# Sharing the one-hot gate rows of the dense-gate build between ScalarE and GpSimd, with reworked semaphores

A Trainium2 kernel in raw Bass, reviewed for correctness before it was run.

## The reference

~~~python
import math
import jax, jax.numpy as jnp
from jax import lax
import numpy as np
D_MODEL = 1024
BATCH = 1
SEQ = 256
DEPTH = 1
DEC_BATCH = 1
DEC_SEQ = 512
PAST_LEN = 128
GRID_W = 64
N_HEADS = 16
N_KV_HEADS = 4
HEAD_DIM = 64
ATTN_Q_WIDTH = N_HEADS * HEAD_DIM
ATTN_KV_WIDTH = N_KV_HEADS * HEAD_DIM
ROPE_THETA = 10000.0
Q_BLOCK = 128
SG_WIDTH = 1024
SG_GROUPS = 8
SG_GROUP_DIM = SG_WIDTH // SG_GROUPS
SG_CHUNK = 128
N_BRANCHES = 2
IN_SPLITS = (ATTN_Q_WIDTH,
             ATTN_Q_WIDTH + ATTN_KV_WIDTH,
             ATTN_Q_WIDTH + 2 * ATTN_KV_WIDTH,
             ATTN_Q_WIDTH + 2 * ATTN_KV_WIDTH + 2 * SG_WIDTH)
IN_WIDTH = ATTN_Q_WIDTH + 2 * ATTN_KV_WIDTH + 2 * SG_WIDTH + N_BRANCHES * D_MODEL
N_MEM = 256
XA_HEADS = 4
XA_HEAD_DIM = D_MODEL // XA_HEADS
PEER_HEADS = 8
PEER_N_KEYS = 128
PEER_N_EXPERTS = PEER_N_KEYS * PEER_N_KEYS
PEER_D_KEY = 256
PEER_HALF = PEER_D_KEY // 2
PEER_TOPK = 16
PEER_TOKEN_BLOCK = 128
EPS = 1e-6
kernel_name = 'hybrid_gqa_sgu_peer_encoder'
def rmsnorm(x, g):
    x32 = x.astype(jnp.float32)
    y = x32 * lax.rsqrt(jnp.mean(x32 * x32, axis=-1, keepdims=True) + EPS)
    return (y * g.astype(jnp.float32)).astype(x.dtype)
def axial_rope_tables(n_tokens):
    rows = n_tokens // GRID_W
    row_pos = jnp.repeat(jnp.arange(rows, dtype=jnp.float32), GRID_W)
    col_pos = jnp.tile(jnp.arange(GRID_W, dtype=jnp.float32), rows)
    n_freq = HEAD_DIM // 4
    inv_freq = ROPE_THETA ** (-jnp.arange(n_freq, dtype=jnp.float32) / n_freq)
    ang_r = row_pos[:, None] * inv_freq[None, :]
    ang_c = col_pos[:, None] * inv_freq[None, :]
    return jnp.cos(ang_r), jnp.sin(ang_r), jnp.cos(ang_c), jnp.sin(ang_c)
def _rotate(x, cos, sin):
    x1, x2 = jnp.split(x, 2, axis=-1)
    c = cos[None, :, None, :]
    s = sin[None, :, None, :]
    return jnp.concatenate([x1 * c - x2 * s, x2 * c + x1 * s], axis=-1)
def apply_axial_rope(x, cos_r, sin_r, cos_c, sin_c):
    x32 = x.astype(jnp.float32)
    xr, xc = jnp.split(x32, 2, axis=-1)
    out = jnp.concatenate([_rotate(xr, cos_r, sin_r), _rotate(xc, cos_c, sin_c)], axis=-1)
    return out.astype(x.dtype)
def block_attention(q, k, v):
    B, S = q.shape[0], q.shape[1]
    n_blk = S // Q_BLOCK
    grp = N_HEADS // N_KV_HEADS
    scale = 1.0 / math.sqrt(HEAD_DIM)
    qb = q.reshape(B, n_blk, Q_BLOCK, N_KV_HEADS, grp, HEAD_DIM).transpose(1, 0, 3, 4, 2, 5)
    def one_block(q_blk):
        s = jnp.einsum('bkgqd,bskd->bkgqs', q_blk, k).astype(jnp.float32) * scale
        p = jax.nn.softmax(s, axis=-1).astype(v.dtype)
        return jnp.einsum('bkgqs,bskd->bkgqd', p, v)
    o = lax.map(one_block, qb)
    return o.transpose(1, 0, 4, 2, 3, 5).reshape(B, S, ATTN_Q_WIDTH)
def spatial_gating(z, norm_g, w_s, b_s):
    B, S = z.shape[0], z.shape[1]
    u, v = jnp.split(z, 2, axis=-1)
    v = rmsnorm(v, norm_g)
    vc = v.reshape(B, S // SG_CHUNK, SG_CHUNK, SG_GROUPS, SG_GROUP_DIM)
    sv = jnp.einsum('gpq,bnqgc->bnpgc', w_s, vc) + b_s.T[:, :, None]
    return u * sv.reshape(B, S, SG_WIDTH)
def cross_attention(h, mem_n, wq, wkv, wo):
    B, S = h.shape[0], h.shape[1]
    M = mem_n.shape[1]
    q = (h @ wq).reshape(B, S, XA_HEADS, XA_HEAD_DIM)
    k, v = jnp.split(mem_n @ wkv, 2, axis=-1)
    k = k.reshape(B, M, XA_HEADS, XA_HEAD_DIM)
    v = v.reshape(B, M, XA_HEADS, XA_HEAD_DIM)
    s = jnp.einsum('bshd,bmhd->bhsm', q, k).astype(jnp.float32) * (1.0 / math.sqrt(XA_HEAD_DIM))
    p = jax.nn.softmax(s, axis=-1).astype(v.dtype)
    o = jnp.einsum('bhsm,bmhd->bshd', p, v).reshape(B, S, D_MODEL)
    return o @ wo
def peer_ffn(h, w_q, sub_k1, sub_k2, e_down, e_up):
    B, S, D = h.shape
    n_tok = B * S
    hb = h.reshape(n_tok // PEER_TOKEN_BLOCK, PEER_TOKEN_BLOCK, D)
    def one_block(xb):
        n = xb.shape[0]
        q = (xb @ w_q).reshape(n, PEER_HEADS, PEER_D_KEY)
        q1, q2 = jnp.split(q, 2, axis=-1)
        s1 = jnp.einsum('nhd,hkd->nhk', q1, sub_k1).astype(jnp.float32)
        s2 = jnp.einsum('nhd,hkd->nhk', q2, sub_k2).astype(jnp.float32)
        v1, i1 = lax.top_k(s1, PEER_TOPK)
        v2, i2 = lax.top_k(s2, PEER_TOPK)
        cand = (v1[..., :, None] + v2[..., None, :]).reshape(n, PEER_HEADS, PEER_TOPK * PEER_TOPK)
        top_s, top_c = lax.top_k(cand, PEER_TOPK)
        e1 = jnp.take_along_axis(i1, top_c // PEER_TOPK, axis=-1)
        e2 = jnp.take_along_axis(i2, top_c % PEER_TOPK, axis=-1)
        idx = e1 * PEER_N_KEYS + e2
        g = jax.nn.softmax(top_s, axis=-1).astype(xb.dtype)
        act = jax.nn.gelu(jnp.einsum('nhkd,nd->nhk', e_down[idx], xb))
        return jnp.einsum('nhk,nhkd->nd', g * act, e_up[idx])
    return lax.map(one_block, hb).reshape(B, S, D)
def encoder_layer(x, mem, norm_mix_g, w_in, q_norm_g, k_norm_g, sg_norm_g, sg_w, sg_b,
                  w_attn_o, w_sg_o, w_out, norm_xa_g, norm_mem_g, wq_xa, wkv_xa, wo_xa,
                  norm_ffn_g, w_peer_q, peer_k1, peer_k2, expert_down, expert_up):
    B, S = x.shape[0], x.shape[1]
    h = rmsnorm(x, norm_mix_g)
    proj = h @ w_in
    q, k, v, z_sg, gate_logits = jnp.split(proj, IN_SPLITS, axis=-1)
    q = rmsnorm(q.reshape(B, S, N_HEADS, HEAD_DIM), q_norm_g)
    k = rmsnorm(k.reshape(B, S, N_KV_HEADS, HEAD_DIM), k_norm_g)
    v = v.reshape(B, S, N_KV_HEADS, HEAD_DIM)
    cos_r, sin_r, cos_c, sin_c = axial_rope_tables(S)
    q = apply_axial_rope(q, cos_r, sin_r, cos_c, sin_c)
    k = apply_axial_rope(k, cos_r, sin_r, cos_c, sin_c)
    attn_branch = block_attention(q, k, v) @ w_attn_o
    sg_branch = spatial_gating(jax.nn.gelu(z_sg), sg_norm_g, sg_w, sg_b) @ w_sg_o
    g_attn, g_sg = jnp.split(jax.nn.sigmoid(gate_logits), N_BRANCHES, axis=-1)
    x = x + (g_attn * attn_branch + g_sg * sg_branch) @ w_out
    x = x + cross_attention(rmsnorm(x, norm_xa_g), rmsnorm(mem, norm_mem_g), wq_xa, wkv_xa, wo_xa)
    x = x + peer_ffn(rmsnorm(x, norm_ffn_g), w_peer_q, peer_k1, peer_k2, expert_down, expert_up)
    return x
def setup_inputs(seed: int = 0) -> dict:
    key = jax.random.key(seed)
    ks = jax.random.split(key, 32)
    f32 = jnp.float32
    def nrm(k, shape, scale):
        return jax.random.normal(k, shape, dtype=f32) * scale
    def gain(k, shape):
        return 1.0 + 0.02 * jax.random.normal(k, shape, dtype=f32)
    return {
        'x_prompt': nrm(ks[0], (BATCH, SEQ, D_MODEL), 1.0),
        'x_sample': nrm(ks[1], (DEC_BATCH, DEC_SEQ, D_MODEL), 1.0),
        'mem_prompt': nrm(ks[2], (BATCH, N_MEM, D_MODEL), 1.0),
        'mem_sample': nrm(ks[3], (DEC_BATCH, N_MEM, D_MODEL), 1.0),
        'norm_mix_g': gain(ks[4], (DEPTH, D_MODEL)),
        'w_in': nrm(ks[5], (DEPTH, D_MODEL, IN_WIDTH), D_MODEL ** -0.5),
        'q_norm_g': gain(ks[6], (DEPTH, HEAD_DIM)),
        'k_norm_g': gain(ks[7], (DEPTH, HEAD_DIM)),
        'sg_norm_g': gain(ks[8], (DEPTH, SG_WIDTH)),
        'sg_w': nrm(ks[9], (DEPTH, SG_GROUPS, SG_CHUNK, SG_CHUNK), 0.5 * SG_CHUNK ** -0.5),
        'sg_b': 1.0 + nrm(ks[10], (DEPTH, SG_GROUPS, SG_CHUNK), 0.1),
        'w_attn_o': nrm(ks[11], (DEPTH, ATTN_Q_WIDTH, D_MODEL), ATTN_Q_WIDTH ** -0.5),
        'w_sg_o': nrm(ks[12], (DEPTH, SG_WIDTH, D_MODEL), SG_WIDTH ** -0.5),
        'w_out': nrm(ks[13], (DEPTH, D_MODEL, D_MODEL), D_MODEL ** -0.5),
        'norm_xa_g': gain(ks[14], (DEPTH, D_MODEL)),
        'norm_mem_g': gain(ks[15], (DEPTH, D_MODEL)),
        'wq_xa': nrm(ks[16], (DEPTH, D_MODEL, D_MODEL), D_MODEL ** -0.5),
        'wkv_xa': nrm(ks[17], (DEPTH, D_MODEL, 2 * D_MODEL), D_MODEL ** -0.5),
        'wo_xa': nrm(ks[18], (DEPTH, D_MODEL, D_MODEL), D_MODEL ** -0.5),
        'norm_ffn_g': gain(ks[19], (DEPTH, D_MODEL)),
        'w_peer_q': nrm(ks[20], (DEPTH, D_MODEL, PEER_HEADS * PEER_D_KEY), D_MODEL ** -0.5),
        'peer_k1': nrm(ks[21], (DEPTH, PEER_HEADS, PEER_N_KEYS, PEER_HALF), PEER_HALF ** -0.5),
        'peer_k2': nrm(ks[22], (DEPTH, PEER_HEADS, PEER_N_KEYS, PEER_HALF), PEER_HALF ** -0.5),
        'expert_down': nrm(ks[23], (DEPTH, PEER_N_EXPERTS, D_MODEL), D_MODEL ** -0.5),
        'expert_up': nrm(ks[24], (DEPTH, PEER_N_EXPERTS, D_MODEL), 0.5),
        'final_norm_g': gain(ks[25], (D_MODEL,)),
    }
def reference(x_prompt, x_sample, mem_prompt, mem_sample, norm_mix_g, w_in, q_norm_g, k_norm_g,
              sg_norm_g, sg_w, sg_b, w_attn_o, w_sg_o, w_out, norm_xa_g, norm_mem_g, wq_xa, wkv_xa,
              wo_xa, norm_ffn_g, w_peer_q, peer_k1, peer_k2, expert_down, expert_up, final_norm_g):
    xp = x_prompt
    xs = x_sample
    for l in range(DEPTH):
        params = (norm_mix_g[l], w_in[l], q_norm_g[l], k_norm_g[l], sg_norm_g[l], sg_w[l], sg_b[l],
                  w_attn_o[l], w_sg_o[l], w_out[l], norm_xa_g[l], norm_mem_g[l], wq_xa[l], wkv_xa[l],
                  wo_xa[l], norm_ffn_g[l], w_peer_q[l], peer_k1[l], peer_k2[l], expert_down[l],
                  expert_up[l])
        xp = encoder_layer(xp, mem_prompt, *params)
        xs = encoder_layer(xs, mem_sample, *params)
    y_prompt = rmsnorm(xp, final_norm_g)
    y_sample = rmsnorm(xs, final_norm_g)
    return (y_prompt, y_sample)
_drawn_inputs = setup_inputs
def setup_inputs(seed=0):
    import zlib
    import numpy as np
    out = dict(_drawn_inputs(seed))
    spreads = {}
    factors = {'q_norm_g': 5.885,
     'k_norm_g': 6.486,
     'sg_norm_g': 3.93,
     'norm_xa_g': 5.134,
     'norm_mem_g': 4.058,
     'final_norm_g': 7.861,
     'norm_ffn_g': 5.814}
    for name, (base, spread) in spreads.items():
        noise = np.random.default_rng([zlib.crc32(name.encode()), seed]).standard_normal(out[name].shape)
        drawn = base * np.exp(spread * noise) if base else spread * noise
        out[name] = __import__('jax').numpy.asarray(drawn.astype(out[name].dtype))
    for name, factor in factors.items():
        out[name] = (out[name] * factor).astype(out[name].dtype)
    return out
~~~

## The kernel before

This version passed the check below.

Parts that the change does not touch are left out, as marked.

~~~python
from contextlib import ExitStack
import numpy as np
import concourse.bass as bass
from concourse import mybir
F32 = mybir.dt.float32
F32R = mybir.dt.float32r
I32 = mybir.dt.int32
BF16 = mybir.dt.bfloat16
U32 = mybir.dt.uint32
ALU = mybir.AluOpType
ACT = mybir.ActivationFunctionType
AX_X = mybir.AxisListType.X
P = 128
D = 1024
KB = D // P
CH = 512
HK = KB // 2
SAMPLE, PROMPT = 512, 256
NT = (SAMPLE + PROMPT) // P
TOK = NT * P
NH, NKV, HD = 16, 4, 64
MEM = 256
XH, XD = 4, 256
NM = MEM // P
G_SG = 8
PH, NK, TOPK = 8, 128, 16
NE = PH * TOPK
EPS = 1e-6
LOWEST = -3.4e38
ND = 3
NG = NT - ND
DENSE = ND * P
BW = 4
BB = 2 * BW
NBODY = NK // BB
WT = 32
NPR = PROMPT // P * NE
RAW = 4
W_KV, W_Q, W_U, W_VS, W_GA, W_GS = 0, 1, 3, 5, 7, 9
W_AO, W_SO, W_OUT, W_XKV, W_XQ, W_XO, W_PQ, W_END = 11, 13, 15, 17, 21, 23, 25, 29
# ... lines 41 to 49 left out
PAIRED = [(cb // 2, (cb % 2) * 2 * P, cb % 2 == 0, cb, slice(0, 2 * P), 2 * (cb // 2) + 2) for cb in range(4)]
class Pool:
# ... lines 52 to 79 left out
    def sb(self, name, shape, dt=F32):
        return self.ctx.enter_context(self.nc.sbuf_tensor(Pool.unique(name), shape, dt))
    def sem(self, name):
        handle = self.nc.alloc_semaphore(name=Pool.unique(name))
        Pool.stage.append(handle)
        return handle
    def kept(self, name):
        return Pool.semaphores.enter_context(self.nc.semaphore(name))
class Rows:
    K = 6
# ... lines 90 to 112 left out
class Stream:
    KEPT = (*range(2, 12), *range(46, 58))
    def __init__(self, nc, ctx, wall):
# ... lines 116 to 120 left out
        self.rests = nc.dram_tensor("weight_rests", (len(self.KEPT), P, HK, CH), F32).ap()
# ... lines 122 to 133 left out
    def rest(self, sp, h):
        if self.is_loaded(h):
            sp.wait_ge(self.hi_done, h + 1)
            sp.wait_ge(self.lo_stored[h % 2], 16 * self.of_slot(2 * W_END - 1 - (h + 1) % 2, self.is_stored))
            sp.dma_start(self.lo[:, h % 2].bitcast(F32), self.rests[self.KEPT.index(h - 2 * W_END)]).then_inc(self.lo_loaded[h % 2], 16)
            return
        sp.wait_ge(self.lo_done, self.made(h))
        if self.is_stored(h):
            sp.dma_start(self.rests[self.KEPT.index(h)], self.lo[:, h % 2].bitcast(F32)).then_inc(self.lo_stored[h % 2], 16)
    def load(self, sp, first, end):
        for h in range(first, end):
# ... lines 145 to 318 left out
class Choice:
    HERE = 3
    WIDE = 4
    SPLIT = WIDE * TOPK
    NC = SPLIT + (TOPK - WIDE) * WIDE
    LOOK = 2 * 2 * TOPK
# ... lines 325 to 354 left out
    def link(self, dve, last):
        last.then_inc(self.chain, 1)
        self.links += 1
        dve.wait_ge(self.chain, self.links)
    def rank(self, dve, r, aside=lambda: None):
        NT, pos, shifted, part_b, start = self.NT, self.pos, self.shifted, self.part_b, self.start
# ... lines 361 to 393 left out
        if r >= 1:
# ... lines 395 to 406 left out
            if u == 0:
                dve.wait_ge(self.place_done, 1)
            if u >= 2:
                dve.wait_ge(self.looked_up, u - 1)
            dve.tensor_tensor(self.pick[:, u % 2], part_b[:].rearrange("p h s j -> p (h s j)").unsqueeze(1).broadcast_to(
                (P, TOPK, self.LOOK)), self.place[:], ALU.is_equal).then_inc(self.marked, 1)
            dve.wait_ge(self.marked, u + 1)
    def shift(self, dve):
        g = self.GATE.rearrange("p t (h j) -> p (t h) j", j=TOPK)
        self.link(dve, dve.tensor_copy(self.gsum[:], g[:, :, 0]))
        dve.tensor_tensor(g, g, self.gsum[:].unsqueeze(2).broadcast_to((P, self.NT * PH, TOPK)), ALU.subtract).then_inc(
            self.g_shift, 1)
    def soften(self, act):
        act.wait_ge(self.g_shift, 1)
        act.activation(self.GATE, self.GATE, ACT.Exp).then_inc(self.g_exp, 1)
    def finish(self, dve):
# ... lines 423 to 430 left out
        self.link(dve, dve.reciprocal(self.gsum[:], self.gsum[:]))
        dve.tensor_tensor(g, g, self.gsum[:].unsqueeze(2).broadcast_to((P, self.NT * PH, TOPK)), ALU.mult).then_inc(
            self.listed, 1)
    def look_up(self, pool, r):
# ... lines 435 to 463 left out
def mixer_inputs(nc, block, st, q, bg, x_in, T, Y, qT, kT, v_sb, lin, tr, A, U, GA, GS, stage, ident, gains, choice=None, norm=None, routed=None):
    NT, H = q.nt, q.h0
    Y = Y[:, q.t0:q.t0 + NT, :]
    Pool.next_stage()
    with ExitStack() as ctx:
# ... lines 469 to 479 left out
        STG = 3
        SOFTEN = 5
# ... lines 482 to 486 left out
        NQ = 3 * NT
        NALL = 11 * NT
        spills = [n for n in range(NQ, NALL) if not 5 * NT <= n < 7 * NT]
        SETS = 4 // NT
# ... lines 491 to 516 left out
        def _(pe):
# ... lines 518 to 522 left out
            def qk_turn(n):
                pe.wait_ge(roped, n + 1)
                if n >= 2:
                    pe.wait_ge(copied, n - 1)
                for b in range(4):
                    last = pe.transpose(tr[:, n % 2, b * P:(b + 1) * P], rope[:, n % 2, b * P:(b + 1) * P], ident[:])
# ... lines 529 to 534 left out
        def _(act):
# ... lines 536 to 545 left out
            def copy(n):
# ... lines 547 to 549 left out
                dst = (kT[:, :, t * P:(t + 1) * P] if c == 0 else
                       qT[:, 4 * (c - 1):4 * c, t * P:(t + 1) * P])
                act.activation(dst, src, ACT.Copy).then_inc(copied, 1)
            for c in range(11):
                if 1 <= c <= 3:
# ... lines 555 to 585 left out
        def _(dve):
# ... lines 587 to 591 left out
            if q.first:
                st.split_lo(dve, 1)
            dve.wait_ge(small_in, 64)
            dve.tensor_scalar(qg[:], qg[:], HD ** -0.5, None, ALU.mult).then_inc(table_done, 1)
            dve.wait_ge(table_done, 1)
# ... lines 597 to 680 left out
        def _(pool):
# ... lines 682 to 686 left out
            for dst, src in ((cos[:], A["cos"]),
                             (sin[:], A["sin"]), (qg[:], A["qg"].broadcast_to((P, HD))),
                             (kg[:], A["kg"].broadcast_to((P, HD)))):
                pool.dma_start(dst, src).then_inc(small_in, 16)
            if not q.first:
                for r in range(choice.HERE, choice.units + 1):
# ... lines 693 to 695 left out
        def projected(eng):
            eng.wait_ge(copied, NQ)
            eng.wait_ge(o.freed, NALL)
        def spills_done(eng):
# ... lines 700 to 702 left out
def attention(nc, block, tag, bg, T, ident, lin, tr, units, heads, outs, width_of, scores_of, crossed):
    with ExitStack() as ctx:
        m = Pool(nc, ctx)
        KMAX = max(width_of(u) for u in units)
# ... lines 707 to 712 left out
        N = len(units)
# ... lines 714 to 718 left out
        def _(pe):
# ... lines 720 to 727 left out
            def turn(u):
                pe.wait_ge(normed, u + 1)
                if u >= 3:
                    pe.wait_ge(copied, u - 2)
                for kb in range(width_of(units[u]) // P):
                    last = pe.transpose(lin[:, 3 + u % 3, kb * P:(kb + 1) * P],
                                        probs[:, u % 3, kb * P:(kb + 1) * P], ident[:])
                last.then_inc(turned, 1)
            def values(u):
                pe.wait_ge(copied, u + 1)
                h, t = head_of[units[u][:2]], units[u][2]
                for p in (p for p in outs if p["head"] == h):
# ... lines 740 to 756 left out
        def _(act):
# ... lines 758 to 764 left out
            def copy(u):
# ... lines 766 to 769 left out
                act.activation(pT[:, u % 3, 0:kbs, :],
                               lin[:, 3 + u % 3, 0:kbs * P].rearrange("p (k q) -> p k q", k=kbs),
                               ACT.Copy).then_inc(copied, 1)
            for step in range(N + 4):
                for n, p in enumerate(banks):
# ... lines 775 to 814 left out
def self_attention(nc, block, q, bg, T, qT, kT, v_sb, ident, lin, tr, projected):
    with ExitStack() as ctx:
# ... lines 817 to 829 left out
        def _(pe):
# ... lines 831 to 843 left out
            def turn(p):
                for e in range(2):
                    pe.wait_ge(normed, 2 * p + e + 1)
                    if p >= 1:
                        pe.wait_ge(copied, 2 * p - 1 + e)
                    for kb in range(q.nt):
                        last = pe.transpose(lin[:, 4 + e, kb * P:(kb + 1) * P],
                                            probs[:, p % 3, e, kb * P:(kb + 1) * P], ident[:])
                    last.then_inc(turned, 1)
            def values(p):
                n, t = pairs[p]
                kv = kv_of(n)
                pe.wait_ge(copied, 2 * p + 2)
                if t == 0 and n >= 2:
                    pe.wait_ge(out_lo, n - 1)
# ... lines 859 to 876 left out
        def _(act):
# ... lines 878 to 885 left out
            def copy(p):
# ... lines 887 to 889 left out
                for e in range(2):
                    act.wait_ge(turned, 2 * p + e + 1)
                    act.activation(pT[:, p % 2, e, 0:kbs, :],
                                   lin[:, 4 + e, 0:kbs * P].rearrange("p (k q) -> p k q", k=kbs),
                                   ACT.Copy).then_inc(copied, 1)
            for step in range(N + 4):
                for n in range(NH // 2):
# ... lines 897 to 934 left out
def mixer_outputs(nc, block, st, q, bg, x_in, T, Y, G, lin, tr, A, U, GA, GS, ident, cleared, attended, spills_done):
    NT, H = q.nt, q.h0 + 2 * W_AO
    X, Y = Y, Y[:, q.t0:q.t0 + NT, :]
    with ExitStack() as ctx:
        m = Pool(nc, ctx)
        norm = Norm(nc, ctx, "sg", Y, NT)
        M = G[:, 0:NM, :]
# ... lines 942 to 945 left out
        RING = NT
# ... lines 947 to 957 left out
        NO = 2 * NT
# ... lines 959 to 989 left out
        def _(pe):
# ... lines 991 to 993 left out
            norm.wait(pe)
            pe.wait_ge(small_in, 48)
            pe.wait_ge(o.freed, NO)
            for g in range(G_SG):
# ... lines 998 to 1031 left out
        def _(dve):
            def each(j, oo, use):
                for c in range(2):
# ... lines 1035 to 1046 left out
                    if j == 0 and c == 0:
                        dve.wait_ge(small_in, 48)
                        norm.dve(dve, Y, sgn[:])
            def gated(oo, n, t, cols, s):
                dve.tensor_tensor(G[:, t, cols], lin[:, t, :], s, ALU.mult).then_inc(oo.freed, 1)
            def added(oo, n, t, cols, s):
# ... lines 1053 to 1072 left out
        def _(pool):
# ... lines 1074 to 1078 left out
            for dst, src in ((sgn[:], A["sg_gain"].broadcast_to((P, D))), (sgw[:], A["sgw"]), (sgb[:], A["sgb"])):
                pool.dma_start(dst, src).then_inc(small_in, 16)
            bg.pool(pool)
        def mixed(eng):
            eng.wait_ge(o3.freed, NO)
        return norm_m, mixed
def cross_inputs(nc, block, st, q, bg, x_in, T, Y, G, keysT, vals, lin, tr, A, ident, gains, norm_m, mixed, cleared):
    NT, H = q.nt, q.h0 + 2 * W_XKV
    X, Y = Y, Y[:, q.t0:q.t0 + NT, :]
    with ExitStack() as ctx:
        m = Pool(nc, ctx)
        M = G[:, 0:NM, :]
# ... lines 1091 to 1117 left out
        def _(act):
# ... lines 1119 to 1125 left out
            for c in range(2):
                st.split_hi(act, H + 2 * c + 2)
                square_next(2 * c + 2)
                for bank, col, _, cb, cols, need in PAIRED:
                    act.wait_ge(o_k.ready, 4 * c + need)
                    act.activation(keysT[:, 4 * c + cb, :], lin[:, bank, col:col + MEM], ACT.Copy).then_inc(o_k.freed, 1)
                st.split_hi(act, H + 2 * c + 3)
                square_next(2 * c + 3)
# ... lines 1134 to 1170 left out
def cross_attention(nc, block, q, bg, T, G, keysT, vals, ident, lin, tr, crossed):
# ... lines 1172 to 1174 left out
    NB = XD // P
# ... lines 1176 to 1183 left out
def routing(nc, block, st, q, bg, T, Y, G, H, E12, GATE, IDX, lin, tr, A, ident, gains, attended):
    NT, H0 = q.nt, q.h0 + 2 * W_XO
    tiles = slice(q.t0, q.t0 + NT)
    Y = Y[:, tiles, :]
    with ExitStack() as ctx:
# ... lines 1189 to 1199 left out
        NPC = 4
# ... lines 1201 to 1204 left out
        def _(pe):
# ... lines 1206 to 1212 left out
            turn.pe(pe, normed)
            pe.wait_ge(small_in, 48)
            def scores(c, t):
                i = c * NT + t
# ... lines 1217 to 1219 left out
                for j in range(4):
                    last = pe.matmul(tr[:, i % 2, j * NK:(j + 1) * NK], qT[:, j, t * P:(t + 1) * P],
                                     subk[:, 4 * c + j, :], start=True, stop=True)
                last.then_inc(s_ready, 1)
# ... lines 1224 to 1230 left out
        def _(act):
# ... lines 1232 to 1244 left out
            for c in range(NPC):
# ... lines 1246 to 1249 left out
                st.split_hi(act, H0 + 6 + 2 * c)
                for bank, col, _, cb, cols, need in q.features:
                    act.wait_ge(o_q.ready, 4 * c + need)
                    if c >= 1:
                        act.wait_ge(s_ready, NT * c)
                    act.activation(qT[:, cb, cols], lin[:, bank, col:col + q.n],
                                   ACT.Copy).then_inc(o_q.freed, 1)
                st.split_hi(act, H0 + 7 + 2 * c)
            copy(NPC - 1)
        @block.vector
        def _(dve):
# ... lines 1261 to 1273 left out
            st.split_lo(dve, H0 + 5)
            dve.wait_ge(small_in, 48)
            for r in range(NT):
                last = dve.tensor_tensor(H[:, r, :], G[:, r, :], row[:], ALU.mult)
# ... lines 1278 to 1285 left out
        def _(pool):
            attended(pool)
            for dst, src in ((row[:], A["ffn_row"].broadcast_to((P, D))),
                             (subk[:], A["subk"]), (iota[:], A["iota"])):
                pool.dma_start(dst, src).then_inc(small_in, 16)
            pool.wait_ge(small_in, 48)
            pool.tensor_copy(choice.place[:], iota[:].unsqueeze(2).broadcast_to((P, TOPK, choice.LOOK))).then_inc(
                choice.place_done, 1)
            for r in range(choice.HERE):
                choice.look_up(pool, r)
# ... lines 1296 to 1300 left out
def routing_and_gates(nc, block, st, q, bg, T, Y, G, H, E12, GATE, IDX, WD, lin, tr, A, ident, gains, attended):
# ... lines 1302 to 1304 left out
    with ExitStack() as ctx:
        m = Pool(nc, ctx)
        peer = m.sb("peer", [P, NK * WT])
        qT = peer[:, :4 * 4 * P].rearrange("p (b n) -> p b n", b=4)
        norm = Norm(nc, ctx, "ffn", Y, NT, peer[:, 0:D])
        pairs = m.sb("pairs", [P, ND, 3, P])
        row = pairs[:].rearrange("p t j n -> p (t j n)")[:, 0:D]
        turn = Turn(nc, ctx, "ffnt", G, T, lin, ident, gains[:, 3, :], NT)
        subk = peer[:, 4 * 4 * P:].rearrange("p (j k) -> p j k", k=NK)
        iota = m.sb("iota", [P, TOPK])
        LOOK = 2 * 2 * TOPK
        place = m.sb("place", [P, TOPK, LOOK], BF16)
        begun = bg.done
        score_rows = [G[:].rearrange("p t (u j k) -> p (t u) j k", u=2, j=4),
                      bg.ring[:].rearrange("p t (u j k) -> p (t u) j k", u=2, j=4)]
        left = m.sb("left", [P, 4, NK])
        best, ids = m.sb("best", [P, 2, 4, TOPK]), m.sb("ids", [P, 2, 4, TOPK], U32)
        id_b = m.sb("id_b", [P, 3, 4, TOPK], BF16)
        WIDE = 4
        SPLIT = WIDE * TOPK
        NC = SPLIT + (TOPK - WIDE) * WIDE
        cand, cleft = m.sb("cand", [P, 2, 2, NC]), m.sb("cleft", [P, 2, NC])
        pos, shifted = m.sb("pos", [P, 2, TOPK], U32), m.sb("shifted", [P, 2, 2, TOPK], U32)
        part_b, start = m.sb("part_b", [P, 2, 2, TOPK], BF16), m.sb("start", [P, 2, TOPK])
        pick = m.sb("pick", [P, 2, TOPK, LOOK], BF16)
        gsum = m.sb("gsum", [P, NT * PH])
        small_in, chain, place_done, keys_done = (
            m.sem(f"rt_{x}") for x in ("small_in", "chain", "place_done", "keys_done"))
        halved, paired, ids_read, marked, looked_up, adding = (
            m.sem(f"rt_{x}") for x in ("halved", "paired", "ids_read", "marked", "looked_up", "adding"))
        keys, keys_b = m.sb("keys", [P, NK]), m.sb("keys_b", [P, NK, 2], BF16)
        OCT = 8
        pairs_b = m.sb("pairs_b", [P, ND, P], BF16)
        mark1 = m.sb("mark1", [P, 2, OCT // 2, NK, 2], BF16)
        hot1 = bg.ring[:, 4:6].rearrange("p i (n e) -> p i n e", n=OCT)
        hot2 = st.hi[:].rearrange("p s k c -> p (s k c)").rearrange("p (i n e) -> p i n e", i=4, n=OCT)
        stage = [x.rearrange("p (e t) -> p e t", t=WT) for x in (peer[:], st.raw[:].rearrange("p i k c -> p (i k c)"))]
        stored = [m.kept(f"dg_stored{i}") for i in range(2)]
        QUADS, OCTS, PER = P // 4, P // OCT, P // WT
        turned, copied, softened = (m.sem(f"dg_{x}") for x in ("turned", "copied", "softened"))
        stamped, gated, bank_free, bank_ready = (m.sem(f"dg_{x}") for x in ("stamped", "gated", "bank_free", "bank_ready"))
        o_x, o_q = Outputs(nc, ctx, "xo"), Outputs(nc, ctx, "pq")
        s_ready, s_copied, g_shift, g_exp, h_done = (
            m.sem(x) for x in ("s_ready", "s_copied", "g_shift", "g_exp", "h_done"))
        NPC = 4
        UNITS = NPC * NT
        raw_d = G[:].rearrange("p b (k e) -> p b k e", k=KB)
        raw_u = bg.ring[:, 0:RAW]
        d_in, u_in = ([m.kept(f"ex_{x}_in{i}") for i in range(RAW)] for x in "du")
        listed = m.sem("dg_listed")
        GATHERED, DENSE_TILES = 0, (1, 2, 3)
        order = [(c, t) for c in range(NPC) for t in (1, 2)] + [(c, 3) for c in range(NPC)] + [(c, 0) for c in range(NPC)]
        scored = [(c, t) for c in range(NPC - 1) for t in range(NT)] + [(NPC - 1, t) for t in (1, 2, 3, 0)]
        ROUTED = [1 + max(u for u, x in enumerate(order) if x[1] == t) for t in (*DENSE_TILES, GATHERED)]
        PER_UNIT = 6
        NEXT = OCTS - 2
        AFTER = {1: 2, 2: 4 * PER_UNIT, 3: ND * OCTS - 1}
        EARLY, ROWS_XO, ROWS_FIRST = 3, 8, 14
        def scores_at(c, t):
            return score_rows[c // 2][:, c % 2 * NT + t]
        @block.sync
        def _(sp):
            st.load(sp, H0 + 2, H0 + 2 * (W_END - W_XO) + 2)
            def store(i, x):
                n = i * PER + x
                sp.wait_ge(bank_free, (WT // 4) * (n + 1))
                sp.dma_start(WD[n], stage[x % 2]).then_inc(stored[x % 2], 16)
            for i in range(ND):
                for x in range(PER):
                    store(i, x)
                    if (i, x) == (1, 2):
                        sp.wait_ge(halved, 1 + max(u for u, (c, _) in enumerate(order) if c <= 1))
                        for b in range(RAW):
                            sp.dma_start(raw_d[:, b], A["downT"][b]).then_inc(d_in[b], 16)
                    if (i, x) == (2, 1):
                        sp.wait_ge(halved, UNITS)
                        for b in range(RAW):
                            sp.dma_start(raw_u[:, b], A["up"][b * P:(b + 1) * P, :]).then_inc(u_in[b], 16)
        @block.tensor
        def _(pe):
# ... lines 1385 to 1391 left out
            turn.pe(pe, normed)
            pe.wait_ge(small_in, 64)
            made = []
            def scores(c, t):
# ... lines 1396 to 1400 left out
                for j in range(4):
                    last = pe.matmul(tr[:, i % 2, j * NK:(j + 1) * NK], qT[:, j, t * P:(t + 1) * P],
                                     subk[:, 4 * c + j, :], start=True, stop=True)
                last.then_inc(s_ready, 1)
# ... lines 1405 to 1410 left out
            def turn_pairs(i):
# ... lines 1412 to 1414 left out
                if i >= 2:
                    pe.wait_ge(copied, i - 1)
                for j in range(3):
                    src = GATE[:, t, :] if j == 2 else E12[:, t, j, :]
                    last = pe.transpose(lin[:, 4 + i % 2, j * P:(j + 1) * P], src, ident[:])
                last.then_inc(turned, 1)
            turn_pairs(0)
            for i in range(ND):
                for x in range(QUADS):
                    if x == 2 * NEXT and i + 1 < ND:
                        turn_pairs(i + 1)
                    n = i * QUADS + x
                    pe.wait_ge(gated, n // 2 + 1)
                    if n >= 4:
                        pe.wait_ge(bank_free, n - 3)
                    for k in range(4):
                        o, slot = x // 2, 4 * (x % 2) + k
                        last = pe.matmul(lin[:, n % 4, :].rearrange("p (e t) -> p t e", t=4)[:, k, :], hot2[:, o % 4, slot, :].bitcast(F32),
                                         hot1[:, o % 2, slot, :], start=True, stop=True, skip_group_check=True)
                    last.then_inc(bank_ready, 1)
        @block.scalar
        def _(act):
# ... lines 1437 to 1449 left out
            for c in range(NPC):
# ... lines 1451 to 1456 left out
                st.split_hi(act, H0 + 6 + 2 * c)
                for bank, col, _, cb, cols, need in q.features:
                    act.wait_ge(o_q.ready, 4 * c + need)
                    if c >= 1:
                        act.wait_ge(s_ready, NT * c)
                    act.activation(qT[:, cb, cols], lin[:, bank, col:col + q.n],
                                   ACT.Copy).then_inc(o_q.freed, 1)
                st.split_hi(act, H0 + 7 + 2 * c)
            copy(NPC - 1)
            def soften(i):
                t = (*DENSE_TILES, GATHERED)[i]
                act.wait_ge(g_shift, i + 1)
                act.activation(GATE[:, t, :], GATE[:, t, :], ACT.Exp).then_inc(g_exp, 1)
            def gate(i, r):
                n = i * OCTS + r
                act.wait_ge(stamped, n + 1)
                if n >= 2:
                    act.wait_ge(bank_ready, 2 * n - 2)
                for k in range(OCT):
                    col = OCT * r + k
                    last = act.activation(hot1[:, r % 2, k, :], mark1[:, r % 2, k // 2, :, k % 2], ACT.Copy,
                                          scale=pairs[:, i, 2, col:col + 1])
                last.then_inc(gated, 1)
            def unload(i, x):
                n, b = i * QUADS + x, x // (WT // 4)
                s, t0 = b % 2, 4 * (x % (WT // 4))
                if t0 == 0 and i * PER + b >= 2:
                    act.wait_ge(stored[s], 16 * ((i * PER + b) // 2))
                act.wait_ge(bank_ready, n + 1)
                act.activation(stage[s][:, :, t0:t0 + 4], lin[:, n % 4, :].rearrange("p (e t) -> p e t", t=4),
                               ACT.Copy).then_inc(bank_free, 1)
            def copy_pairs(i):
                act.wait_ge(turned, i + 1)
                act.activation(pairs_b[:, i, :], lin[:, 4 + i % 2, 0:P], ACT.Copy)
                act.activation(pairs[:, i].rearrange("p j n -> p (j n)"), lin[:, 4 + i % 2, 0:3 * P], ACT.Copy).then_inc(
                    copied, 1)
            soften(0)
            copy_pairs(0)
            for i in range(ND):
                act.wait_ge(copied, i + 1)
                for r in range(OCTS + 1):
                    for late, n in AFTER.items():
                        if r < OCTS and i * OCTS + r == n:
                            soften(late)
                    if r < OCTS:
                        gate(i, r)
                    if r == NEXT and i + 1 < ND:
                        copy_pairs(i + 1)
                    if r > 0:
# ... lines 1506 to 1508 left out
        def _(dve):
            links = 0
            def link(*instructions):
                nonlocal links
                for x in instructions:
                    x.then_inc(chain, 1)
                    links += 1
                dve.wait_ge(chain, links)
            for c in range(2):
                bg.dve(dve, ROWS_XO)
# ... lines 1519 to 1532 left out
            st.split_lo(dve, H0 + 5)
            dve.wait_ge(small_in, 64)
            dve.tensor_tensor(H[:, NG - 1, :], G[:, GATHERED, :], row, ALU.mult).then_inc(h_done, 1)
            def pick_experts(r, aside=lambda: None):
                rows = []
                if r < UNITS:
                    dve.wait_ge(s_copied, scored.index(order[r]) + 1)
                    sc = scores_at(*order[r])
                    if r >= 2:
# ... lines 1542 to 1574 left out
                    dve.wait_ge(halved, r + 1)
                if r >= 1:
                    u = r - 1
                    dve.tensor_scalar(shifted[:, 0], pos[:], 4, None, ALU.logical_shift_right)
                    link(dve.tensor_scalar(shifted[:, 1], pos[:], 2, None, ALU.logical_shift_right))
                    a_, b_ = part_b[:, :, 0, :], part_b[:, :, 1, :]
                    skip = SPLIT - WIDE * WIDE
                    link(dve.scalar_tensor_tensor(out=a_, in0=shifted[:, 1], scalar=float(-skip // WIDE),
                                                  in1=shifted[:, 0], op0=ALU.add, op1=ALU.max))
                    link(dve.tensor_scalar(start[:], a_, float(WIDE), float(skip), ALU.mult, ALU.add))
                    link(dve.scalar_tensor_tensor(out=start[:], in0=a_, scalar=float(TOPK), in1=start[:],
                                                  op0=ALU.mult, op1=ALU.min))
                    link(dve.scalar_tensor_tensor(out=b_, in0=pos[:], scalar=0.0, in1=start[:], op0=ALU.add,
                                                  op1=ALU.subtract))
                    if u == 0:
                        dve.wait_ge(place_done, 1)
                    if u >= 2:
                        dve.wait_ge(looked_up, u - 1)
                    dve.tensor_tensor(pick[:, u % 2], part_b[:].rearrange("p h s j -> p (h s j)").unsqueeze(1).broadcast_to(
                        (P, TOPK, LOOK)), place[:], ALU.is_equal).then_inc(marked, 1)
                    aside()
                    dve.wait_ge(marked, u + 1)
            def shift(i):
                t = (*DENSE_TILES, GATHERED)[i]
                v, top = GATE[:, t, :].rearrange("p (h j) -> p h j", j=TOPK), gsum[:, i * PH:(i + 1) * PH]
                link(dve.tensor_copy(top, v[:, :, 0]))
                dve.tensor_tensor(v, v, top.unsqueeze(2).broadcast_to((P, PH, TOPK)), ALU.subtract).then_inc(g_shift, 1)
            def finish(i):
                t = (*DENSE_TILES, GATHERED)[i]
                v, total = GATE[:, t, :].rearrange("p (h j) -> p h j", j=TOPK), gsum[:, i * PH:(i + 1) * PH]
                dve.wait_ge(g_exp, i + 1)
                link(dve.tensor_reduce(total, v, AX_X, ALU.add))
                link(dve.reciprocal(total, total))
                dve.tensor_tensor(v, v, total.unsqueeze(2).broadcast_to((P, PH, TOPK)), ALU.mult).then_inc(softened, 1)
            def one_row():
                bg.dve(dve, 1)
            stamps = 0
            def stamp():
                nonlocal stamps
                n = stamps
                i, r = n // OCTS, n % OCTS
                stamps += 1
                if r == 0:
                    dve.wait_ge(copied, i + 1)
                if n >= 4:
                    dve.wait_ge(bank_ready, 2 * n - 6)
                if n == 0:
                    dve.wait_ge(keys_done, 1)
                dve.tensor_tensor(hot2[:, r % 4], keys[:].unsqueeze(1).broadcast_to((P, OCT, NK)),
                                  pairs[:, i, 1, OCT * r:OCT * (r + 1)].unsqueeze(2).broadcast_to((P, OCT, NK)), ALU.is_equal)
                if n >= 2:
                    dve.wait_ge(gated, n - 1)
                two = pairs_b[:, i, OCT * r:OCT * (r + 1)].rearrange("p (o j) -> p o j", j=2)
                last = dve.tensor_tensor(mark1[:, r % 2], keys_b[:].unsqueeze(1).broadcast_to((P, OCT // 2, NK, 2)),
                                         two.unsqueeze(2).broadcast_to((P, OCT // 2, NK, 2)), ALU.is_equal)
                last.then_inc(stamped, 1)
            bg.dve(dve, ROWS_FIRST)
            assert all(st.is_loaded(H0 + h) for h in range(6, 12))
            for r in range(EARLY):
                pick_experts(r, one_row)
            bg.finish(dve)
            for r in range(EARLY, 8):
                pick_experts(r)
            shift(0)
            pick_experts(8)
            finish(0)
            for r in range(9, UNITS + 1):
                if r == 9:
                    shift(1)
# ... lines 1644 to 1650 left out
            shift(3)
            while stamps < ND * OCTS:
                stamp()
            finish(3)
            dve.wait_ge(softened, 4)
            dve.wait_ge(looked_up, UNITS)
            dve.scalar_tensor_tensor(out=IDX[:, NPR:], in0=E12[:, GATHERED, 0, :], scalar=float(NK),
                                     in1=E12[:, GATHERED, 1, :], op0=ALU.mult, op1=ALU.add).then_inc(listed, 1)
        @block.gpsimd
        def _(pool):
            attended(pool)
            for dst, src in ((row, A["ffn_row"].broadcast_to((P, D))),
                             (subk, A["subk"]), (iota[:], A["iota"]), (keys[:], A["keys"])):
                pool.dma_start(dst, src).then_inc(small_in, 16)
            pool.wait_ge(small_in, 64)
            pool.tensor_copy(place[:], iota[:].unsqueeze(2).broadcast_to((P, TOPK, LOOK))).then_inc(place_done, 1)
            pool.tensor_copy(keys_b[:], keys[:].unsqueeze(2).broadcast_to((P, NK, 2))).then_inc(keys_done, 1)
            taken = begun + 2 * ROWS_XO + NT - 1 + ROWS_FIRST
            def more_rows(n):
                nonlocal taken
                taken += n
                bg.pool(pool, min(taken + bg.K, bg.end))
            more_rows(0)
            sums = 0
            for r in range(UNITS + 1):
                u = r
                if r == EARLY:
                    bg.pool(pool, bg.end)
                if u < UNITS:
                    if r < EARLY:
                        more_rows(4)
                    pool.wait_ge(halved, u + 1)
                    v = best[:, u % 2].rearrange("p (h s) a -> p h s a", s=2)
                    for cols, aa, bb in ((slice(0, SPLIT), slice(0, WIDE), slice(0, TOPK)),
                                         (slice(SPLIT, NC), slice(WIDE, TOPK), slice(0, WIDE))):
                        shape = (P, 2, aa.stop - aa.start, bb.stop)
                        last = pool.tensor_tensor(cand[:, u % 2, :, cols].rearrange("p h (a b) -> p h a b", b=bb.stop),
                                                  v[:, :, 0, aa].unsqueeze(3).broadcast_to(shape),
                                                  v[:, :, 1, bb].unsqueeze(2).broadcast_to(shape), ALU.add)
                    last.then_inc(paired, 1)
                    pool.tensor_copy(id_b[:, u % 3], ids[:, u % 2]).then_inc(ids_read, 1)
                    if r < EARLY:
                        more_rows(1)
                u = r - 1
                if u >= 0:
                    pool.wait_ge(marked, u + 1)
                    pool.wait_ge(ids_read, u + 1)
                    pv = pick[:, u % 2].rearrange("p a (s j) -> p s a j", s=4)
                    pool.tensor_tensor(pv, pv, id_b[:, u % 3].unsqueeze(3).broadcast_to((P, 4, TOPK, TOPK)),
                                       ALU.mult).then_inc(adding, 1)
                    for half in (8, 4, 2):
                        sums += 1
                        pool.wait_ge(adding, sums)
                        pool.tensor_tensor(pick[:, u % 2, 0:half], pick[:, u % 2, 0:half], pick[:, u % 2, half:2 * half],
                                           ALU.add).then_inc(adding, 1)
                    sums += 1
                    pool.wait_ge(adding, sums)
                    c, t = order[u]
                    x = pick[:, u % 2].rearrange("p a (h s j) -> p a h s j", h=2, s=2)
                    pool.tensor_tensor(E12[:, t, :, 2 * c * TOPK:2 * (c + 1) * TOPK].rearrange("p s (h j) -> p h s j", h=2),
                                       x[:, 0], x[:, 1], ALU.add).then_inc(looked_up, 1)
                    if r < EARLY:
                        more_rows(1)
        def gated_all(eng):
            eng.wait_ge(bank_free, ND * QUADS)
            eng.wait_ge(listed, 1)
        def gates_stored(eng):
            for i in range(2):
                eng.wait_ge(stored[i], 16 * ND * PER // 2)
    return raw_d, raw_u, d_in, u_in, bg.ring[:, RAW:RAW + 2], bg.arrived, gated_all, gates_stored
def experts(nc, block, st, first_blocks, T, Y, H, IDX, dots, GATE, WD, lin, tr, A, outs):
    with ExitStack() as ctx:
        m = Pool(nc, ctx)
        raw_d, raw_u, d_in, u_in, free, arrived, gated_all, gates_stored = first_blocks
        spare, more = st.raw[:].rearrange("p i k c -> p (i k c)").rearrange("p (r d) -> p r d", d=D), m.sb("rows", [P, 4, D])
        rows = [(spare if k < 4 else more)[:, k % 4, :] for k in range(8)]
        wd = m.sb("wd", [P, 2, DENSE // WT, BW, WT])
        d_hi, d_lo = (x[:, 0].rearrange("p a c -> p (a c)").rearrange("p (i k e) -> p i k e", i=2, k=KB) for x in (st.hi, st.lo))
        u_hi, u_lo = (x[:, 1].rearrange("p a c -> p (a c)").rearrange("p (i d) -> p i d", i=2) for x in (st.hi, st.lo))
        gl = m.sb("gl", [P, 2, DENSE])
        c_hi, c_lo = m.sb("c_hi", [P, 2, DENSE], F32R), m.sb("c_lo", [P, 2, DENSE], F32R)
        RB = 4 * BB
        now, dots_now = m.sb("now", [P, 2, 8], I32), m.sb("dots_now", [P, RB])
        squares, final_row = free[:, 0], free[:, 1]
        FRONT = PROMPT // P
# ... lines 1736 to 1747 left out
        SINGLE, MIXED, LAST = NPR // RB, (NPR + NE) // RB, NBODY - 1
# ... lines 1749 to 1971 left out
def layer(nc, A, outs):
    U, GA, GS = (nc.dram_tensor(x, (4, P, D), F32).ap() for x in ("u_rows", "attn_gate_rows", "sg_gate_rows"))
    WD = nc.dram_tensor("dense_gates", (DENSE // WT, P, NK, WT), F32).ap()
    passes = [Pass(0, 0, PROMPT // P), Pass(1, PROMPT // P, SAMPLE // P)]
    with ExitStack() as ctx:
        Pool.begin(ctx)
        m = Pool(nc, ctx)
        lin = ctx.enter_context(nc.psum_tensor("lin", [P, 6, CH], F32))
        tr = ctx.enter_context(nc.psum_tensor("tr", [P, 2, CH], F32))
        Y = m.sb("Y", [P, NT, D])
        GATE, IDX, H = m.sb("GATE", [P, NT, NE]), m.sb("IDX", [P, NPR + NE], I32), m.sb("H", [P, NG, D])
        dots = m.sb("dots", [P, NPR + NE])
        T = m.sb("T_hi", [P, KB, SAMPLE], F32R), m.sb("T_lo", [P, KB, SAMPLE], F32R)
        ident, E12 = m.sb("ident", [P, P]), m.sb("E12", [P, NT, 2, NE])
        x_in = [m.kept(f"x_in{t}") for t in range(NT)]
        with ExitStack() as c1:
# ... lines 1988 to 1991 left out
            G = n.sb("G", [P, 4, D])
# ... lines 1993 to 2032 left out
def kernel(**inputs):
# ... lines 2034 to 2058 left out
    A = {k: nc.dram_tensor(f"in_{k}", v.shape, mybir.dt.from_np(v.dtype), kind="ExternalInput").ap()
         for k, v in arrays.items()}
    outs = [nc.dram_tensor(f"out_{n}", (s, D), F32, kind="ExternalOutput").ap()
# ... lines 2062 to 2067 left out
~~~

## The change

The dense-gate build makes 48 octets of gate-scaled one-hot rows (`hot1`), until now all by ScalarE from VectorE marks. The change gives every third octet to GpSimd, which builds `hot1` in one fused compare-and-multiply from `keys` and `pairs`, so VectorE skips `mark1` and ScalarE skips eight activations for those octets. ScalarE relays GpSimd's completion into `gated`, so TensorE and VectorE keep their existing waits. `place_done` and `keys_done` merge into `tables_done`, which frees a semaphore for `pool_gated`.

~~~diff
--- before.py
+++ after.py
@@ -1327,10 +1327,10 @@
         pos, shifted = m.sb("pos", [P, 2, TOPK], U32), m.sb("shifted", [P, 2, 2, TOPK], U32)
         part_b, start = m.sb("part_b", [P, 2, 2, TOPK], BF16), m.sb("start", [P, 2, TOPK])
         pick = m.sb("pick", [P, 2, TOPK, LOOK], BF16)
         gsum = m.sb("gsum", [P, NT * PH])
-        small_in, chain, place_done, keys_done = (
-            m.sem(f"rt_{x}") for x in ("small_in", "chain", "place_done", "keys_done"))
+        small_in, chain, tables_done, pool_gated = (
+            m.sem(f"rt_{x}") for x in ("small_in", "chain", "tables_done", "pool_gated"))
         halved, paired, ids_read, marked, looked_up, adding = (
             m.sem(f"rt_{x}") for x in ("halved", "paired", "ids_read", "marked", "looked_up", "adding"))
         keys, keys_b = m.sb("keys", [P, NK]), m.sb("keys_b", [P, NK, 2], BF16)
         OCT = 8
@@ -1358,8 +1358,9 @@
         ROUTED = [1 + max(u for u, x in enumerate(order) if x[1] == t) for t in (*DENSE_TILES, GATHERED)]
         PER_UNIT = 6
         NEXT = OCTS - 2
         AFTER = {1: 2, 2: 4 * PER_UNIT, 3: ND * OCTS - 1}
+        BY_POOL = [n for n in range(ND * OCTS) if n % 6 in (1, 4)]
         EARLY, ROWS_XO, ROWS_FIRST = 3, 8, 14
         def scores_at(c, t):
             return score_rows[c // 2][:, c % 2 * NT + t]
         @block.sync
@@ -1469,8 +1470,12 @@
                 act.activation(GATE[:, t, :], GATE[:, t, :], ACT.Exp).then_inc(g_exp, 1)
             def gate(i, r):
                 n = i * OCTS + r
                 act.wait_ge(stamped, n + 1)
+                if n in BY_POOL:
+                    act.wait_ge(pool_gated, BY_POOL.index(n) + 1)
+                    act.sem_inc(gated, 1)
+                    return
                 if n >= 2:
                     act.wait_ge(bank_ready, 2 * n - 2)
                 for k in range(OCT):
                     col = OCT * r + k
@@ -1586,9 +1591,9 @@
                                                   op0=ALU.mult, op1=ALU.min))
                     link(dve.scalar_tensor_tensor(out=b_, in0=pos[:], scalar=0.0, in1=start[:], op0=ALU.add,
                                                   op1=ALU.subtract))
                     if u == 0:
-                        dve.wait_ge(place_done, 1)
+                        dve.wait_ge(tables_done, 1)
                     if u >= 2:
                         dve.wait_ge(looked_up, u - 1)
                     dve.tensor_tensor(pick[:, u % 2], part_b[:].rearrange("p h s j -> p (h s j)").unsqueeze(1).broadcast_to(
                         (P, TOPK, LOOK)), place[:], ALU.is_equal).then_inc(marked, 1)
@@ -1618,11 +1623,14 @@
                     dve.wait_ge(copied, i + 1)
                 if n >= 4:
                     dve.wait_ge(bank_ready, 2 * n - 6)
                 if n == 0:
-                    dve.wait_ge(keys_done, 1)
-                dve.tensor_tensor(hot2[:, r % 4], keys[:].unsqueeze(1).broadcast_to((P, OCT, NK)),
+                    dve.wait_ge(tables_done, 2)
+                last = dve.tensor_tensor(hot2[:, r % 4], keys[:].unsqueeze(1).broadcast_to((P, OCT, NK)),
                                   pairs[:, i, 1, OCT * r:OCT * (r + 1)].unsqueeze(2).broadcast_to((P, OCT, NK)), ALU.is_equal)
+                if n in BY_POOL:
+                    last.then_inc(stamped, 1)
+                    return
                 if n >= 2:
                     dve.wait_ge(gated, n - 1)
                 two = pairs_b[:, i, OCT * r:OCT * (r + 1)].rearrange("p (o j) -> p o j", j=2)
                 last = dve.tensor_tensor(mark1[:, r % 2], keys_b[:].unsqueeze(1).broadcast_to((P, OCT // 2, NK, 2)),
@@ -1662,24 +1670,37 @@
             for dst, src in ((row, A["ffn_row"].broadcast_to((P, D))),
                              (subk, A["subk"]), (iota[:], A["iota"]), (keys[:], A["keys"])):
                 pool.dma_start(dst, src).then_inc(small_in, 16)
             pool.wait_ge(small_in, 64)
-            pool.tensor_copy(place[:], iota[:].unsqueeze(2).broadcast_to((P, TOPK, LOOK))).then_inc(place_done, 1)
-            pool.tensor_copy(keys_b[:], keys[:].unsqueeze(2).broadcast_to((P, NK, 2))).then_inc(keys_done, 1)
+            pool.tensor_copy(place[:], iota[:].unsqueeze(2).broadcast_to((P, TOPK, LOOK))).then_inc(tables_done, 1)
+            pool.tensor_copy(keys_b[:], keys[:].unsqueeze(2).broadcast_to((P, NK, 2))).then_inc(tables_done, 1)
             taken = begun + 2 * ROWS_XO + NT - 1 + ROWS_FIRST
             def more_rows(n):
                 nonlocal taken
                 taken += n
                 bg.pool(pool, min(taken + bg.K, bg.end))
             more_rows(0)
+            def gate(r, hooks):
+                for n in (6 * (r - 9) + x for x in hooks):
+                    if n in BY_POOL:
+                        i, o = n // OCTS, n % OCTS
+                        pool.wait_ge(copied, i + 1)
+                        pool.wait_ge(bank_ready, 2 * n - 2)
+                        for k in range(OCT):
+                            col = OCT * o + k
+                            last = pool.tensor_scalar(hot1[:, o % 2, k, :], keys[:], pairs[:, i, 0, col:col + 1],
+                                                      pairs[:, i, 2, col:col + 1], ALU.is_equal, ALU.mult)
+                        last.then_inc(pool_gated, 1)
             sums = 0
             for r in range(UNITS + 1):
                 u = r
                 if r == EARLY:
                     bg.pool(pool, bg.end)
                 if u < UNITS:
                     if r < EARLY:
                         more_rows(4)
+                    if r >= 9:
+                        gate(r, (0, 1, 2, 3))
                     pool.wait_ge(halved, u + 1)
                     v = best[:, u % 2].rearrange("p (h s) a -> p h s a", s=2)
                     for cols, aa, bb in ((slice(0, SPLIT), slice(0, WIDE), slice(0, TOPK)),
                                          (slice(SPLIT, NC), slice(WIDE, TOPK), slice(0, WIDE))):
@@ -1690,8 +1711,10 @@
                     last.then_inc(paired, 1)
                     pool.tensor_copy(id_b[:, u % 3], ids[:, u % 2]).then_inc(ids_read, 1)
                     if r < EARLY:
                         more_rows(1)
+                if r >= 9:
+                    gate(r, (4,) if r < UNITS else (0, 1, 2, 3, 4))
                 u = r - 1
                 if u >= 0:
                     pool.wait_ge(marked, u + 1)
                     pool.wait_ge(ids_read, u + 1)
@@ -1710,8 +1733,10 @@
                     pool.tensor_tensor(E12[:, t, :, 2 * c * TOPK:2 * (c + 1) * TOPK].rearrange("p s (h j) -> p h s j", h=2),
                                        x[:, 0], x[:, 1], ALU.add).then_inc(looked_up, 1)
                     if r < EARLY:
                         more_rows(1)
+                    if r >= 9:
+                        gate(r, (5,))
         def gated_all(eng):
             eng.wait_ge(bank_free, ND * QUADS)
             eng.wait_ge(listed, 1)
         def gates_stored(eng):
~~~

## The check

The check is the build for the chip, then a run in the instruction-level simulator with its race detector on. The run must end, and the outputs must be finite and agree with the reference within bounds. The ways it can end:

A. it passes
B. a data race: two accesses to the same memory (SBUF, PSUM or DRAM) that nothing orders, a PSUM bank conflict among them
C. a semaphore race: a wait that different increments can meet, or an increment or clear that is not ordered with a wait and can change what the wait sees
D. deadlock or hang: instructions wait on each other for ever, whether the build finds the cycle, the simulator stops, or the run times out
E. NaN or inf turns up in an output or on the way
F. wrong values: finite, but they differ from the reference by more than the check allows
G. a read of memory that was never written or still holds another tile's data, or an access out of bounds
H. the build refuses the kernel: no space, an operand or instruction that the hardware rules do not allow, or a check of the builder such as low-precision accumulation
I. the chip stops the program with an error

## The review, before the run

**Counts.** `BY_POOL` is every n with n % 3 == 1, so 1, 4, …, 46: 16 of 48 octets. GpSimd's hooks at r = 9..15 are (0–3), (4), (5), and at r = 16 (0–4), (5). They cover n = 0..47 once, in order, so `BY_POOL.index(n) + 1` matches the increments of `pool_gated`. `gated` still totals 48 and `stamped` 48.

**`hot1` reuse.** Octet n uses slot n % 2. GpSimd waits `bank_ready >= 2n-2`, so quads up to 2n-3 are finished, which is octet n-2, the slot's last reader. ScalarE's octets keep the same wait. For n = 1 the wait is 0. The ring's earlier use is closed by `copied >= 1`, which follows VectorE's `finish(0)` and so `bg.finish(dve)`.

**Inputs and values.** `pairs[:, i]` is covered by `copied >= i+1`, and `keys` by `small_in >= 64`. Both pointer scalars are fp32. `(keys == e1) * gate` equals the old mark times scale. Shapes are [P, 128] on both sides. No PSUM operand reaches GpSimd.

**`hot2`.** VectorE still waits `bank_ready >= 2n-6`. ScalarE waits `stamped >= n+1` before the relay, so TensorE learns of both operands.

**`tables_done`.** Two GpSimd copies increment it in program order; the waits for 1 and 2 match that order.

**Deadlock.**
- Hook 1 of trip r needs octets up to the last of trip r-1. VectorE stamps those without needing GpSimd's trip r.
- Hook 4 comes after `paired` and needs octets up to position 2 of its own trip.
- At r = 16, n = 46 needs `bank_ready >= 90`, so octets through 44. VectorE stamps them before its last wait on `looked_up`.
- n = 16 needs `copied >= 2`, which depends on octets up to 14 and earlier look-ups only.
- No cycle found, though some VectorE stamp positions are not shown.

**The relay, least trusted.** Two kinds of instruction on ScalarE now increment `gated`. One is the activation's own `last.then_inc(gated, 1)`. The other is `act.sem_inc(gated, 1)`, placed after `act.wait_ge(pool_gated, BY_POOL.index(n) + 1)`.

The Trainium skill's PSUM page says that semaphore operations run on the sequencer, which waits only for earlier engine instructions to be dispatched, not completed. It asks for the increment on the producing instruction, or on a drain. No drain or self-wait stands here.

Take n = 1. `gate(0, 0)` dispatches eight activations, the last to raise `gated` to 1. `gate(0, 1)` follows at once, since r = 0 has no unload. Its waits are `stamped >= 2` and `pool_gated >= 1`:
- VectorE's stamp 1 skips the `gated` wait and needs only the `hot2` write.
- GpSimd needs only `copied >= 1` and `bank_ready >= 0`.

Neither implies that ScalarE finished octet 0, so the relay can be the first increment. TensorE's `pe.wait_ge(gated, n // 2 + 1)` for quad 0 is then met while ScalarE still writes `hot1[:, 0]`. Stamp 2's `dve.wait_ge(gated, n - 1)` is also met, and VectorE overwrites `mark1[:, 0]` while ScalarE reads it.

At n = 4, unloads of octet 2 stand between gate 3 and the relay, but they wait on `bank_ready` for octet 2. `pool_gated >= 2` also implies only octet 2. Octet 3's increment remains unordered with the relay. Only n = 16 is safe: unloading octet 15 waits for TensorE to have consumed octet 15.

Typical timing may give the intended order, because GpSimd starts late and works longer. A detector that separates sequencer from engine completion would still see one threshold that two increments can meet. If it treats the queue as strictly serial, the version passes. If the relay overtakes in the run itself, the report would be a memory race on `hot1` or `mark1`.

Chances: A 33%, B 17%, C 38%, D 5%, E 1%, F 2%, G 1%, H 2%, I 1%.

Forecast: C

## The result

The version failed with a semaphore race.

~~~text
SemaphoreRace: Activation (I-13435) increments semaphore 163:dg_gated from 1 to 2 and is not ordered after DVE (I-14665)'s wait for it >= 1, which can be met by Activation (I-13432) (incremented it to 1) and also by this update: on hardware the wait may pass after either.
~~~

## The repair

A later version passed the same check. Against the failing version:

~~~diff
--- before.py
+++ after.py
@@ -1467,18 +1467,19 @@
             def soften(i):
                 t = (*DENSE_TILES, GATHERED)[i]
                 act.wait_ge(g_shift, i + 1)
                 act.activation(GATE[:, t, :], GATE[:, t, :], ACT.Exp).then_inc(g_exp, 1)
             def gate(i, r):
                 n = i * OCTS + r
                 act.wait_ge(stamped, n + 1)
                 if n in BY_POOL:
                     act.wait_ge(pool_gated, BY_POOL.index(n) + 1)
+                    act.wait_ge(gated, n)
                     act.sem_inc(gated, 1)
                     return
                 if n >= 2:
                     act.wait_ge(bank_ready, 2 * n - 2)
                 for k in range(OCT):
                     col = OCT * r + k
                     last = act.activation(hot1[:, r % 2, k, :], mark1[:, r % 2, k // 2, :, k % 2], ACT.Copy,
                                           scale=pairs[:, i, 2, col:col + 1])
                 last.then_inc(gated, 1)
~~~

## Why

**The fault.** Before the change, all 48 increments of `gated` were attached to ScalarE activations by `last.then_inc(gated, 1)`. Engine instructions of one strict FIFO complete in order, so value n+1 could only mean that octet n was written.

The change adds a second kind of increment on the same semaphore:

- `act.wait_ge(pool_gated, BY_POOL.index(n) + 1)`
- `act.sem_inc(gated, 1)`

`sem_inc` belongs to no activation. It proves that GpSimd finished octet n. It does not prove that ScalarE's own preceding activations have completed.

**The message, counted out.** In the code shown, the only DVE wait for `gated` >= 1 is `dve.wait_ge(gated, n - 1)` at n = 2. Stamp 1 is in `BY_POOL` and returns before that line.

The increment from 0 to 1 belongs to the eighth activation of `gate(0, 0)`. The increment from 1 to 2 is the relay in `gate(0, 1)`. No unload stands between the two, because unloading sits under `if r > 0:`. The numbers I-13432 and I-13435 fit this: an activation, two waits, then the `sem_inc`. That match is inferred from the code.

The relay's two waits do not cover octet 0:

- `stamped` >= 2 needs stamp 1, which waits for nothing on `gated`.
- `pool_gated` >= 1 needs GpSimd's octet 1, which waits for `copied` >= 1 and `bank_ready` >= 0.

So nothing orders the relay after the activation's increment, and either could be the one that takes `gated` to 1. In the run shown the order was the intended one, 1 and then 2. The tool objects that the wait could pass after either.

**What an early pass would permit.** Stamp 2 could overwrite `mark1[:, 0]` while ScalarE still reads it for octet 0. TensorE waits for the same value in `pe.wait_ge(gated, n // 2 + 1)` at quads 0 and 1, and could read an unfinished `hot1[:, 0]`.

Every `BY_POOL` octet has n % 3 == 1, so the octet before it is always one of ScalarE's own. The pattern can therefore recur, unless another wait stands between, as the unload of octet 15 does before n = 16. At n = 4, for example, neither `stamped` >= 5 nor `pool_gated` >= 2 implies that octet 3 is finished.

**The repair.** One line does it: `act.wait_ge(gated, n)` before the `sem_inc`. Octets 0 to n-1 each contribute one increment, so `gated` >= n means that all of them have landed. The relay can then only move the value from n to n+1.

The repair does not order the relay after DVE's wait. It makes the relay unable to be the increment that first meets that wait. The old code had the same freedom: nothing made octet 1's increment follow DVE's wait, and it passed.

The new wait cannot hang on ScalarE's own work, because all earlier increments of `gated` are issued earlier in the same stream. This cures the ordering, since it waits for real completion. The diff contains no other change, so GpSimd's `gate` hooks, `tables_done` and the `hot2` path stay as they were, and the later version passed.

**Not settled.** The report names one pair of increments and one waiter. Whether the other relays or TensorE's waits would have been reported next is not run. No wrong value was observed.

## On a chip

It could do harm: the Trainium skill's PSUM page says that semaphore operations run on the sequencer, which waits only for earlier engine instructions to be dispatched, so the relay could raise `gated` while octet 0's activations are still running. TensorE could then read a half-written `hot1` slot and VectorE could overwrite `mark1` under ScalarE, giving wrong dense gates without an error. How often the timing would allow it is not run.

## The review in hindsight

The forecast was right, and so was the site. The deciding step was to treat `act.sem_inc(gated, 1)` as a different kind of increment from `last.then_inc(gated, 1)`, and then to ask at n = 1 whether either of the relay's waits implies that octet 0 is complete. The review noticed that stamp 1 skips its `gated` wait and that GpSimd's `bank_ready` wait is 0 there, which closes both indirect routes. It also named stamp 2's wait, the one in the report.

It held back a third of its weight for a pass, on the ground that the detector might treat the queue as strictly serial. The code could not settle that; the run did. No real flaw shows in the argument.

## What to carry to other kernels

When one semaphore is raised both by engine instructions and by a bare semaphore operation on the same engine, program order does not put the bare increment after the earlier completions. For each relay, check whether its waits, or another wait that stands before it on the same engine, imply every earlier increment of the semaphore it raises; if not, and a wait on that semaphore can be met by either increment, the relay needs an ordering of its own. The repair waits first for the count that all earlier increments add up to, which proves them here because no later increment can be issued before the relay. Look hardest at the first trips, where reuse waits are for zero and order nothing.
